# Building the Strassen-style token combinations for the gate/up products during the output projection, with PSUM as scratch in both FFN halves

A Trainium2 kernel in Tile, reviewed for correctness before it was run.

## The reference

~~~python
import math
import jax, jax.numpy as jnp
from jax import lax
import numpy as np
D_MODEL = 2048
BATCH = 1
SEQ = 256
DEPTH = 1
ATT_HEADS = 8
ATT_QK_DIM = 128
ATT_V_DIM = 2 * ATT_QK_DIM
ATT_WIDTH = ATT_HEADS * ATT_V_DIM
ATT_Q_WIDTH = ATT_HEADS * 2 * ATT_QK_DIM
Q_BLOCK = 128
SSM_HEADS = 32
SSM_HEAD_DIM = 64
SSM_WIDTH = SSM_HEADS * SSM_HEAD_DIM
SSM_GROUPS = 4
SSM_STATE = 128
SSM_CONV = 4
SSM_CHUNK = 128
SSM_CONV_DIM = SSM_WIDTH + 2 * SSM_GROUPS * SSM_STATE
MIX_WIDTH = ATT_WIDTH + SSM_WIDTH
IN_WIDTH = 2 * ATT_Q_WIDTH + ATT_WIDTH + SSM_WIDTH + SSM_CONV_DIM + SSM_HEADS
D_FF = -(-8 * D_MODEL // (3 * 256)) * 256
RMS_EPS = 1e-6
SUB_EPS = 1e-5
kernel_name = "hymba_diffattn_ssd_hybrid_block"
def rmsnorm(x, w, eps=RMS_EPS):
    xf = x.astype(jnp.float32)
    y = xf * lax.rsqrt(jnp.mean(xf * xf, axis=-1, keepdims=True) + eps)
    return (y * w.astype(jnp.float32)).astype(x.dtype)
def alibi_slopes(n):
    start = 2.0 ** (-8.0 / n)
    return jnp.asarray([start ** (i + 1) for i in range(n)], dtype=jnp.float32)
def diff_attention(q, k, v, lam, subln_w, lambda_init):
    b, s = q.shape[0], q.shape[1]
    nb = s // Q_BLOCK
    scale = ATT_QK_DIM ** -0.5
    slopes = alibi_slopes(ATT_HEADS)
    kpos = jnp.arange(s)
    qb = q.reshape(b, nb, Q_BLOCK, ATT_HEADS, 2, ATT_QK_DIM).transpose(1, 0, 2, 3, 4, 5)
    def one_block(args):
        q_blk, start = args
        qpos = start + jnp.arange(Q_BLOCK)
        dist = qpos[:, None] - kpos[None, :]
        bias = -slopes[:, None, None] * dist.astype(jnp.float32)
        sc = jnp.einsum('bqhcd,bkhcd->bhcqk', q_blk, k).astype(jnp.float32) * scale
        sc = sc + bias[None, :, None]
        sc = jnp.where(dist >= 0, sc, -jnp.inf)
        p = jax.nn.softmax(sc, axis=-1)
        p = p[:, :, 0] - lam * p[:, :, 1]
        return jnp.einsum('bhqk,bkhe->bqhe', p.astype(v.dtype), v)
    o = lax.map(one_block, (qb, jnp.arange(nb) * Q_BLOCK))
    o = o.transpose(1, 0, 2, 3, 4).reshape(b, s, ATT_HEADS, ATT_V_DIM)
    o = rmsnorm(o, subln_w, SUB_EPS) * (1.0 - lambda_init)
    return o.reshape(b, s, ATT_WIDTH)
def causal_dwconv(u, w, bias):
    c = u.shape[-1]
    out = lax.conv_general_dilated(u, w[:, None, :], window_strides=(1,), padding=[(SSM_CONV - 1, 0)],
                                   dimension_numbers=('NWC', 'WIO', 'NWC'), feature_group_count=c)
    return out + bias
def ssd_scan(xdt, adt, bm, cm):
    b, s, h, p = xdt.shape
    c = s // SSM_CHUNK
    g, r, n, l = SSM_GROUPS, h // SSM_GROUPS, SSM_STATE, SSM_CHUNK
    X = xdt.reshape(b, c, l, g, r, p)
    A = adt.reshape(b, c, l, g, r).transpose(0, 3, 4, 1, 2)
    Bm = bm.reshape(b, c, l, g, n)
    Cm = cm.reshape(b, c, l, g, n)
    A_cs = jnp.cumsum(A, axis=-1)
    seg = A_cs[..., :, None] - A_cs[..., None, :]
    causal = jnp.tril(jnp.ones((l, l), dtype=bool))
    Lmat = jnp.exp(jnp.where(causal, seg, -jnp.inf))
    CB = jnp.einsum('bclgn,bcsgn->bcgls', Cm, Bm)
    y_diag = jnp.einsum('bcgls,bgrcls,bcsgrp->bclgrp', CB, Lmat, X)
    decay_states = jnp.exp(A_cs[..., -1:] - A_cs)
    states = jnp.einsum('bcsgn,bgrcs,bcsgrp->bcgrpn', Bm, decay_states, X)
    chunk_decay = jnp.exp(A_cs[..., -1])
    def step(hstate, inp):
        st, dec = inp
        new = hstate * dec[..., None, None] + st
        return new, hstate
    h0 = jnp.zeros((b, g, r, p, n), dtype=jnp.float32)
    _, prev = lax.scan(step, h0, (states.transpose(1, 0, 2, 3, 4, 5), chunk_decay.transpose(3, 0, 1, 2)))
    prev = prev.transpose(1, 0, 2, 3, 4, 5)
    y_off = jnp.einsum('bclgn,bcgrpn,bgrcl->bclgrp', Cm, prev, jnp.exp(A_cs))
    return (y_diag + y_off).reshape(b, s, h, p)
def ssd_mixer(z, xbc, dt_raw, conv_w, conv_b, dt_bias, a_log, d_skip, norm_w):
    b, s = z.shape[0], z.shape[1]
    xbc = jax.nn.silu(causal_dwconv(xbc, conv_w, conv_b))
    gn = SSM_GROUPS * SSM_STATE
    xs, bm, cm = jnp.split(xbc, [SSM_WIDTH, SSM_WIDTH + gn], axis=-1)
    xs = xs.reshape(b, s, SSM_HEADS, SSM_HEAD_DIM)
    dt = jax.nn.softplus(dt_raw.astype(jnp.float32) + dt_bias.astype(jnp.float32))
    A = -jnp.exp(a_log.astype(jnp.float32))
    xf = xs.astype(jnp.float32)
    y = ssd_scan(xf * dt[..., None], dt * A,
                 bm.reshape(b, s, SSM_GROUPS, SSM_STATE).astype(jnp.float32),
                 cm.reshape(b, s, SSM_GROUPS, SSM_STATE).astype(jnp.float32))
    y = y + d_skip.astype(jnp.float32)[:, None] * xf
    y = y.reshape(b, s, SSM_WIDTH) * jax.nn.silu(z.astype(jnp.float32))
    yg = y.reshape(b, s, SSM_GROUPS, SSM_WIDTH // SSM_GROUPS)
    yg = yg * lax.rsqrt(jnp.mean(yg * yg, axis=-1, keepdims=True) + SUB_EPS)
    y = yg.reshape(b, s, SSM_WIDTH) * norm_w.astype(jnp.float32)
    return y.astype(z.dtype)
def setup_inputs(seed: int = 0) -> dict:
    key = jax.random.key(seed)
    ks = jax.random.split(key, 20)
    f32 = jnp.float32
    nrm = lambda k, shape, sc: jax.random.normal(k, shape, f32) * sc
    dt_init = jnp.exp(jax.random.uniform(ks[8], (DEPTH, SSM_HEADS), f32, math.log(1e-3), math.log(1e-1)))
    return {
        "x": jax.random.normal(ks[0], (BATCH, SEQ, D_MODEL), f32),
        "norm_mix_w": 1.0 + nrm(ks[1], (DEPTH, D_MODEL), 0.02),
        "w_in": nrm(ks[2], (DEPTH, D_MODEL, IN_WIDTH), D_MODEL ** -0.5),
        "lambda_q1": nrm(ks[3], (DEPTH, ATT_QK_DIM), 0.1),
        "lambda_k1": nrm(ks[4], (DEPTH, ATT_QK_DIM), 0.1),
        "lambda_q2": nrm(ks[5], (DEPTH, ATT_QK_DIM), 0.1),
        "lambda_k2": nrm(ks[6], (DEPTH, ATT_QK_DIM), 0.1),
        "subln_w": 1.0 + nrm(ks[7], (DEPTH, ATT_V_DIM), 0.02),
        "conv_w": jax.random.uniform(ks[9], (DEPTH, SSM_CONV, SSM_CONV_DIM), f32, -0.5, 0.5),
        "conv_b": nrm(ks[10], (DEPTH, SSM_CONV_DIM), 0.01),
        "dt_bias": dt_init + jnp.log(-jnp.expm1(-dt_init)),
        "a_log": jnp.log(jax.random.uniform(ks[11], (DEPTH, SSM_HEADS), f32, 1.0, 16.0)),
        "d_skip": 1.0 + nrm(ks[12], (DEPTH, SSM_HEADS), 0.01),
        "ssm_norm_w": 1.0 + nrm(ks[13], (DEPTH, SSM_WIDTH), 0.02),
        "w_out": nrm(ks[14], (DEPTH, MIX_WIDTH, D_MODEL), MIX_WIDTH ** -0.5),
        "norm_ffn_w": 1.0 + nrm(ks[15], (DEPTH, D_MODEL), 0.02),
        "w_gate": nrm(ks[16], (DEPTH, D_MODEL, D_FF), D_MODEL ** -0.5),
        "w_up": nrm(ks[17], (DEPTH, D_MODEL, D_FF), D_MODEL ** -0.5),
        "w_down": nrm(ks[18], (DEPTH, D_FF, D_MODEL), D_FF ** -0.5),
        "norm_final_w": 1.0 + nrm(ks[19], (D_MODEL,), 0.02),
    }
def reference(x, norm_mix_w, w_in, lambda_q1, lambda_k1, lambda_q2, lambda_k2, subln_w,
              conv_w, conv_b, dt_bias, a_log, d_skip, ssm_norm_w, w_out,
              norm_ffn_w, w_gate, w_up, w_down, norm_final_w):
    b, s = x.shape[0], x.shape[1]
    offs = np.cumsum([ATT_Q_WIDTH, ATT_Q_WIDTH, ATT_WIDTH, SSM_WIDTH, SSM_CONV_DIM]).tolist()
    for layer in range(DEPTH):
        lambda_init = 0.8 - 0.6 * math.exp(-0.3 * layer)
        h = rmsnorm(x, norm_mix_w[layer])
        proj = h @ w_in[layer]
        q, k, v, z, xbc, dt_raw = jnp.split(proj, offs, axis=-1)
        q = q.reshape(b, s, ATT_HEADS, 2, ATT_QK_DIM)
        k = k.reshape(b, s, ATT_HEADS, 2, ATT_QK_DIM)
        v = v.reshape(b, s, ATT_HEADS, ATT_V_DIM)
        lam = (jnp.exp(jnp.sum(lambda_q1[layer].astype(jnp.float32) * lambda_k1[layer].astype(jnp.float32)))
               - jnp.exp(jnp.sum(lambda_q2[layer].astype(jnp.float32) * lambda_k2[layer].astype(jnp.float32)))
               + lambda_init)
        att = diff_attention(q, k, v, lam, subln_w[layer], lambda_init)
        ssm = ssd_mixer(z, xbc, dt_raw, conv_w[layer], conv_b[layer], dt_bias[layer],
                        a_log[layer], d_skip[layer], ssm_norm_w[layer])
        x = x + jnp.concatenate([att, ssm], axis=-1) @ w_out[layer]
        h = rmsnorm(x, norm_ffn_w[layer])
        x = x + (jax.nn.silu(h @ w_gate[layer]) * (h @ w_up[layer])) @ w_down[layer]
    return rmsnorm(x, norm_final_w)
_first_inputs = setup_inputs
def setup_inputs(seed=0):
    import zlib
    import numpy as np
    out = dict(_first_inputs(seed))
    spreads = {}
    factors = {'lambda_q1': 2.924,
     'subln_w': 6.12,
     'conv_b': 5.09,
     'd_skip': 8.0,
     'ssm_norm_w': 4.87,
     'norm_ffn_w': 4.74,
     'norm_final_w': 2.919}
    for name, (base, spread) in spreads.items():
        noise = np.random.default_rng([zlib.crc32(name.encode()), seed]).standard_normal(out[name].shape)
        drawn = base * np.exp(spread * noise) if base else spread * noise
        out[name] = __import__('jax').numpy.asarray(drawn.astype(out[name].dtype))
    for name, factor in factors.items():
        out[name] = (out[name] * factor).astype(out[name].dtype)
    return out
_narrow_inputs = setup_inputs
def setup_inputs(seed=0):
    out = dict(_narrow_inputs(seed))
    wider = {'subln_w': 3.23,
     'dt_bias': 6.04,
     'a_log': 8.79,
     'd_skip': 8.65,
     'ssm_norm_w': 3.25,
     'norm_final_w': 3.27}
    for name, times in wider.items():
        mean = out[name].mean()
        out[name] = (mean + times * (out[name] - mean)).astype(out[name].dtype)
    return out
_drawn_inputs = setup_inputs
def setup_inputs(seed=0):
    import zlib
    import numpy as np
    out = dict(_drawn_inputs(seed))
    spreads = {}
    factors = {}
    for name, (base, spread) in spreads.items():
        noise = np.random.default_rng([zlib.crc32(name.encode()), seed]).standard_normal(out[name].shape)
        drawn = base * np.exp(spread * noise) if base else spread * noise
        out[name] = __import__('jax').numpy.asarray(drawn.astype(out[name].dtype))
    for name, factor in factors.items():
        out[name] = (out[name] * factor).astype(out[name].dtype)
    return out
~~~

## The kernel before

This version passed the check below.

Parts that the change does not touch are left out, as marked.

~~~python
import math
from contextlib import ExitStack
import numpy as np
import concourse.bass as bass
import concourse.tile as tile
from concourse import mybir
from concourse._compat import with_exitstack
F32 = mybir.dt.float32
F32R = mybir.dt.float32r
AF = mybir.ActivationFunctionType
ALU = mybir.AluOpType
AX = mybir.AxisListType
PSUM = bass.MemoryType.PSUM
P = 128
D = 2048
T = 256
KT = D // P
AH = 8
SH = 32
SG = 4
NCONV = 24
DFF = 5632
NF = DFF // 512
PARTS = ((0, 6), (6, NF))
PAIRS = (3, 4, 0, 5, 1, 6, 2, 7)
SEVEN = (0, 1, 2)
DOWN = ((1, 3, 5, 0, 6, 7, 2, 8, 9, 4, 10, 11), (1, 3, 0, 5, 6, 2, 7, 8, 4, 9))
DOWN_SEVEN = (0, 2, 4)
# ... lines 29 to 38 left out
MIX_ORDER = (4, 5, 6, 0, 1, 2, 7, 3)
LAM0 = 0.8 - 0.6 * math.exp(-0.3 * 0)
QSC = 128.0 ** -0.5
MASKED = -1e37
C_MIX, C_FFN, C_CW, C_CB, C_LAM = 0, 16, 32, 128, 152
NCOLS = 156
R_DTB, R_ALOG, R_DSK, R_SUB, R_SSM, R_FIN = 0, 32, 64, 96, 352, 2400
NROWS = 4448
K_ID, K_U, K_G, K_ND = 0, 128, 256, 384
NCST = 640
@with_exitstack
def block_kernel(ctx: ExitStack, tc: tile.TileContext, wst, xT, xtm, cols, rows, cst, out):
    nc = tc.nc
    V, A, G, PE = nc.vector, nc.scalar, nc.gpsimd, nc.tensor
    base = ctx.enter_context(tc.tile_pool(name="base", bufs=1))
    psp = ctx.enter_context(tc.tile_pool(name="psp", bufs=4, space=PSUM))
    def pst():
        return psp.tile([P, 512], F32, tag="ps", name="ps")
    def pmm():
        return psp.tile([P, 512], F32, tag="mm", name="pm")
    def pad(pool, n):
        pool.tile([P, n], F32, name="pad")
# ... lines 61 to 72 left out
    colt = base.tile([P, NCOLS], F32, name="colt")
    cs = base.tile([P, NCST], F32, name="cs")
    rowt = base.tile([P, R_SSM], F32, name="rowt")
    nhalf = base.tile([P, 2], F32, name="nhalf")
    ones = base.tile([P, P], F32, name="ones")
# ... lines 78 to 81 left out
    U = cs[:, K_U:K_U + P]
# ... lines 83 to 87 left out
    NCHUNK = wst.shape[0]
    raws, parts, loaded, ready = {}, {}, set(), set()
    DTC = 12
    late, turn = {}, {}
    def w_tile(tag, n, dtype, nbase, nlate):
        if "pool" in late:
            turn[tag] = j = turn.get(tag, -1) + 1
            if j % (nbase + nlate) < nlate:
                return late["pool"].tile([P, n], dtype, tag=f"{tag}x", name=tag, bufs=nlate)
        return base.tile([P, n], dtype, tag=tag, name=tag, bufs=nbase)
# ... lines 98 to 111 left out
    def w_split(i):
# ... lines 113 to 120 left out
        if i == DTC:
            r = raw[:, 0:KT * SH].rearrange("p (k c) -> p k c", c=SH)
            both = base.tile([P, 1024], F32R, tag="whi", name="whi", bufs=4)
# ... lines 124 to 128 left out
        for hf in range(2):
            r = raw[:, hf * 1024:(hf + 1) * 1024]
            hi, lo = w_pair()
            A.copy(hi, r)
            V.tensor_tensor(lo, r, f32(hi), op=ALU.subtract)
            got.append((hi, lo))
        parts[i] = got
    sevens = set()
    def split_two(src, hi, lo):
        A.copy(hi, src)
        V.tensor_tensor(lo, src, f32(hi), op=ALU.subtract)
    def split_seven(raw):
        got = {}
        for names, c in ((("B11",), 0), (("B22", "B21"), 1024)):
            hi, lo = w_pair()
            n = 512 * len(names)
            split_two(raw[:, c:c + n], hi[:, 0:n], lo[:, 0:n])
            for j, name in enumerate(names):
                got[name] = hi[:, j * 512:(j + 1) * 512], lo[:, j * 512:(j + 1) * 512]
        V.tensor_tensor(raw[:, 0:1024], raw[:, 512:1536], raw[:, 0:1024], op=ALU.subtract)
        V.tensor_tensor(raw[:, 1024:1536], raw[:, 1024:1536], raw[:, 0:512], op=ALU.subtract)
        V.tensor_tensor(raw[:, 1536:2048], raw[:, 1536:2048], raw[:, 1024:1536], op=ALU.subtract)
        for names, c in ((("T1", "T3"), 0), (("T2", "T4"), 1024)):
            hi, lo = w_pair()
            split_two(raw[:, c:c + 1024], hi, lo)
            for j, name in enumerate(names):
                got[name] = hi[:, j * 512:(j + 1) * 512], lo[:, j * 512:(j + 1) * 512]
        return got
    class Side:
# ... lines 158 to 161 left out
        def drain(self, budget):
            while self.tasks and budget > 0:
                cost, fn, came = self.tasks[0]
                if came is not None and (Stream.i < came or Stream.i == self.ran):
                    break
                self.tasks.pop(0)
# ... lines 168 to 179 left out
    class Stream:
        i = 0
        behind = []
    def step(mm, budget, post=None):
        i = Stream.i
        w_dma(i)
# ... lines 186 to 193 left out
        mm(parts.pop(i))
        if post is not None:
            post()
        drain(budget)
        Stream.i += 1
    def mm_feat(pm, hl):
        def run(got):
            for hf in range(2):
                hi, lo = got[hf]
                for k in range(8):
                    kk = hf * 8 + k
                    c = slice(k * P, (k + 1) * P)
                    PE.matmul(pm, hi[:, c], hl[:, kk, :], start=(kk == 0), stop=False)
                    PE.matmul(pm[:, 0:T], lo[:, c], hl[:, kk, 0:T], start=False, stop=(kk == KT - 1))
        return run
    def mm_dt(pm):
# ... lines 210 to 213 left out
        return run
    def mm_tok(pms, hl, k0, first, last, toks=(0, 1)):
        def run(got):
            for hf in range(2):
                hi, lo = got[hf]
                for t in toks:
                    for k in range(2):
                        kk = k0 + hf * 2 + k
                        w = slice(k * 512, (k + 1) * 512)
                        xh = hl[:, kk, t * P:(t + 1) * P]
                        xl = hl[:, kk, T + t * P:T + (t + 1) * P]
                        s = first and hf == 0 and k == 0
                        e = last and hf == 1 and k == 1
                        PE.matmul(pms[t], xh, hi[:, w], start=s, stop=False)
                        PE.matmul(pms[t], xh, lo[:, w], start=False, stop=False)
                        PE.matmul(pms[t], xl, hi[:, w], start=False, stop=e)
        return run
    xhl = base.tile([P, KT, 2 * T], F32R, tag="xhl", name="xhl")
    dramp = ctx.enter_context(tc.tile_pool(name="dramp", bufs=1, space=bass.MemoryType.DRAM))
    phase_mix, phase_a, phase_att = ExitStack(), ExitStack(), ExitStack()
    mixp = phase_mix.enter_context(tc.tile_pool(name="mixp", bufs=1, side="right"))
    mixt = mixp.tile([P, 32, T], F32, name="mixt")
    pt = phase_att.enter_context(tc.tile_pool(name="pt", bufs=1))
    pa = phase_a.enter_context(tc.tile_pool(name="pa", bufs=1))
    loaded.add(0)
    raws[0] = base.tile([P, 2048], F32, tag="raw", name="raw", bufs=3)
    xrs = []
    def x_dma():
        qd = len(xrs)
        xr = pt.tile([P, 4, T], F32, tag="v", name="xr", bufs=2)
        xrs.append(xr)
# ... lines 245 to 252 left out
    warm = psp.tile([P, 512], F32, tag="ps", name="warm")
# ... lines 254 to 260 left out
    def x_split(k):
        xr = xrs[k // 4][:, k % 4, :]
        w = colt[:, C_MIX + k:C_MIX + k + 1]
        A.activation(xhl[:, k, 0:T], xr, AF.Copy, scale=w)
        stt(xhl[:, k, T:2 * T], xr, w, f32(xhl[:, k, 0:T]), ALU.mult, ALU.subtract)
    pm0 = [pmm() for _ in range(4)] + [pst() for _ in range(4)]
    def first_chunk(qd, h):
        i = 2 * qd + h
        got = []
        for j in range(4 if h == 0 else 0):
            x_split(qd * 4 + j)
            if qd == 0:
                r = raws[0][:, j * 512:(j + 1) * 512]
                hi = base.tile([P, 1024], F32R, tag="whi", name="whi", bufs=4)
                lo = base.tile([P, 1024], F32R, tag="wlo", name="wlo", bufs=4)
                A.copy(hi[:, 0:512], r)
                V.tensor_tensor(lo[:, 0:512], r, f32(hi[:, 0:512]), op=ALU.subtract)
                got.append((hi, lo, 0))
        if i == 0:
# ... lines 280 to 284 left out
        for j in range(4):
            k = qd * 4 + j
            hi, lo, o = got[j]
            for c in range(4):
                w = slice(o + c * P, o + (c + 1) * P)
                PE.matmul(pm0[4 * h + c], hi[:, w], xhl[:, k, :], start=(k == 0), stop=False)
                PE.matmul(pm0[4 * h + c][:, 0:T], lo[:, w], xhl[:, k, 0:T], start=False, stop=(k == KT - 1))
        w_dma(i + 3)
        if h == 1 and qd < 2:
            x_dma()
        w_split(i + 1)
        Stream.i = i + 1
    ssq = pt.tile([P, 2, 2], F32, name="ssq")
    def sum_squares():
        for t in range(2):
            for j in range(2):
                xr = pt.tile([P, 1024], F32, tag="v", name="xs", bufs=2)
                nc.sync.dma_start(xr, xtm[t, :, j * 1024:(j + 1) * 1024])
                A.activation(xr, xr, AF.Square, accum_out=ssq[:, t, j:j + 1])
    rstd = pt.tile([P, 2], F32, name="rstd")
    rs0 = pt.tile([P, 2], F32, name="rs0")
    rbc = pt.tile([P, T], F32, name="rbc")
    rbq = pt.tile([P, T], F32, name="rbq")
    def diag_tokens(pool, r, tag="dg", n=P):
        dgs = [pool.tile([P, n], F32, tag=tag, name="dg", bufs=2)[:, 0:P] for _ in range(2)]
# ... lines 310 to 312 left out
    def bcast_tokens(dgs, o):
        ps = pst()
        for t in range(2):
            PE.matmul(ps[:, t * P:(t + 1) * P], ones, dgs[t], start=True, stop=True)
        A.copy(o, ps[:, 0:T])
    nlam = pt.tile([P, 1], F32, name="nlam")
    lp = pt.tile([P, 2], F32, name="lp")
    le = pt.tile([P, 2], F32, name="le")
    sub08 = pt.tile([P, T], F32, name="sub08")
# ... lines 322 to 325 left out
    def make_scales(dgs):
        bcast_tokens(dgs, rbc)
        V.tensor_scalar_mul(rbq, rbc, QSC)
        mul(lp, colt[:, C_LAM:C_LAM + 2], colt[:, C_LAM + 2:C_LAM + 4])
        ps = pst()
        PE.matmul(ps[:, 0:2], ones, lp, start=True, stop=True)
        A.activation(le, ps[:, 0:2], AF.Exp)
# ... lines 333 to 335 left out
    def evict_sum(pool, pm, o):
        r = pool.tile([P, T], F32, tag="evr", name="evr", bufs=2)
# ... lines 338 to 342 left out
    dt = pa.tile([P, 2, SH], F32, name="dt")
    adt = pa.tile([P, 2, SH], F32, name="adt")
    acs = pa.tile([P, 2, SH], F32, name="acs")
    acd = dramp.tile([SH, T], F32, name="acd")
    dec0 = pa.tile([P, SH], F32, name="dec0")
    ea1 = pa.tile([P, SH], F32, name="ea1")
    def flat(ap):
        return ap.rearrange("p a b -> p (a b)")
    def make_dt(pm):
        dr = pa.tile([P, T], F32, tag="up", name="dr", bufs=2)
        r = pt.tile([P, T], F32, tag="evr", name="evr", bufs=2)
# ... lines 354 to 356 left out
        mul(dr[SH:2 * SH, :], pm[SH:2 * SH, 0:T], rbc[SH:2 * SH, :])
        ps = pst()
        for t in range(2):
            PE.transpose(ps[:, t * 2 * SH:(t + 1) * 2 * SH], dr[0:2 * SH, t * P:(t + 1) * P], ident[0:2 * SH, 0:2 * SH])
        s = [pa.tile([P, 2, SH], F32, tag=f"dts{j}", name=f"dts{j}") for j in range(4)]
        v, e, t2, pl = s
        for t in range(2):
            add(v[:, t, :], ps[:, 2 * t * SH:(2 * t + 1) * SH], rowt[:, R_DTB:R_DTB + SH])
# ... lines 365 to 370 left out
        mul(t2, e, e)
        V.tensor_scalar_mul(pl, t2, 1.0 / 15.0)
        for c in (13, 11, 9, 7, 5, 3):
            stt(pl, pl, 1.0 / c, t2, ALU.add, ALU.mult)
        stt(pl, pl, 1.0, e, ALU.add, ALU.mult)
        V.tensor_scalar_max(v, v, 0.0)
        stt(dt, pl, 2.0, v, ALU.mult, ALU.add)
        ae = pa.tile([P, SH], F32, name="ae")
        A.activation(ae, rowt[:, R_ALOG:R_ALOG + SH], AF.Exp)
        stt(adt, dt, -1.0, bc_out(ae, 2), ALU.mult, ALU.mult)
        ps = pst()
        PE.matmul(ps[:, 0:SH], cs[:, K_G:K_G + P], adt[:, 0, :], start=True, stop=True)
        for c in range(2):
# ... lines 384 to 386 left out
        V.tensor_copy(flat(acs), ps[:, SH:3 * SH])
        ps = pst()
        for c in range(2):
            PE.transpose(ps[0:SH, c * P:(c + 1) * P], acs[:, c, :], ident)
        act = pa.tile([SH, T], F32, name="act")
        A.copy(act, ps[0:SH, 0:T])
        nc.sync.dma_start(acd, act)
    def conv(pm, j, o):
        up = pa.tile([P, T + 3], F32, tag="up", name="up", bufs=2)
        G.memset(up[:, 0:3], 0.0)
        evict_feat(pt, pm, up[:, 3:T + 3], rbc)
        acc = pa.tile([P, T], F32, tag="acc", name="acc", bufs=2)
# ... lines 399 to 403 left out
    def ssm_group(g):
        h0 = g * 8
        Bf = pa.tile([P, T], F32, tag="Bf", name="Bf", bufs=2)
        Cf = pa.tile([P, T], F32, tag="Cf", name="Cf", bufs=2)
        Bt = pa.tile([P, P], F32, tag="Bt", name="Bt", bufs=2)
        y = pa.tile([P, 2, 512], F32, tag="y", name="y", bufs=1)
        X = pa.tile([P, 2, 512], F32, tag="X", name="X", bufs=1)
        cbm = pa.tile([P, 2, P], F32, tag="cbm", name="cbm", bufs=1)
        st = pa.tile([P, 512], F32, tag="st", name="st", bufs=1)
# ... lines 413 to 415 left out
        def bt():
            ps = pst()
            PE.transpose(ps[:, 0:P], Bf[:, 0:P], ident)
            V.tensor_copy(Bt, ps[:, 0:P])
        def cb():
            ps = pst()
            for c in range(2):
                s = slice(c * P, (c + 1) * P)
                PE.matmul(ps[:, s], Bf[:, s], Cf[:, s], start=True, stop=True)
            mul(cbm, ps[:, 0:T].rearrange("p (c l) -> p c l", c=2), bc_out(U, 2))
        def xs_block(b, sil):
            for c in range(2):
                if b == 0:
                    pxs[c] = pst()
                PE.transpose(pxs[c][:, b * P:(b + 1) * P], sil[:, c * P:(c + 1) * P], ident)
        def xs_done():
# ... lines 432 to 434 left out
        def state():
            Xd = pa.tile([P, 512], F32, tag="Xd", name="Xd", bufs=1)
            mul(q8(Xd), q8(X[:, 0, :]), bc_in(dec0[:, h0:h0 + 8], 64))
            ps = pst()
            PE.matmul(ps, Bt, Xd, start=True, stop=True)
            A.copy(st, ps)
        ys = {}
        def diag(c, hh):
            keep = {}
            def run():
                L = pa.tile([P, 4, P], F32, tag="L", name="L", bufs=2)
                for r in range(4):
                    h = hh * 4 + r
                    V.tensor_scalar(out=L[:, r, :], in0=acr[0][:, h, c * P:(c + 1) * P],
                                    scalar1=acs[:, c, h0 + h:h0 + h + 1], scalar2=0.0,
                                    op0=ALU.subtract, op1=ALU.min)
                A.activation(flat(L), flat(L), AF.Exp)
                mul(L, L, bc_out(cbm[:, c, :], 4))
                keep[0] = L
            def run2():
                if hh == 0:
                    ys[c] = pst()
                for r in range(4):
                    w = slice((hh * 4 + r) * 64, (hh * 4 + r + 1) * 64)
                    PE.matmul(ys[c][:, w], keep[0][:, r, :], X[:, c, w], start=True, stop=True)
            return run, run2
        def y_done(c):
            def run():
                add(y[:, c, :], ys[c], y[:, c, :])
                if c == 1:
                    ps = pst()
                    PE.matmul(ps, Cf[:, P:T], st, start=True, stop=True)
                    yo = pa.tile([P, 512], F32, tag="Xd", name="yo", bufs=1)
# ... lines 468 to 470 left out
        def gate(t, pz):
            s = pa.tile([P, 512], F32, tag="sz", name="sz", bufs=2)
            A.activation(s, pz, AF.Silu, scale=rstd[:, t:t + 1])
            def run():
                mul(s, y[:, t, :], s)
                q = pa.tile([P, 2], F32, tag="zq", name="zq", bufs=2)
                jk = pst()
                A.activation(jk, s, AF.Square, accum_out=q[:, 0:1])
                rsqrt(q[:, 1:2], q[:, 0:1], 512, 1e-5)
                stt(s, s, q[:, 1:2], wz[0], ALU.mult, ALU.mult)
            def run2():
                ps = pst()
                for b in range(4):
                    PE.transpose(ps[:, b * P:(b + 1) * P], s[:, b * P:(b + 1) * P], ident)
# ... lines 485 to 487 left out
        def rows_in():
            wz.append(pa.tile([P, 512], F32, tag="wz", name="wz", bufs=1))
            nc.sync.dma_start(wz[0], rows[:, R_SSM + g * 512:R_SSM + (g + 1) * 512].to_broadcast([P, 512]))
            acr.append(pa.tile([P, 8, T], F32, tag="acr", name="acr", bufs=1))
            row = acd[h0:h0 + 8, :].rearrange("h t -> (h t)").unsqueeze(0).to_broadcast([P, 8 * T])
            nc.sync.dma_start(acr[0], row.rearrange("p (h t) -> p h t", h=8))
        def run_group(budget):
            ssd.later(0, rows_in)
            for what in range(6):
                pm = pmm()
                if what == 0:
                    post = lambda pm=pm: (conv(pm, 16 + g, Bf), ssd.later(0.3, bt, 2))
                elif what == 1:
                    post = lambda pm=pm: (conv(pm, 20 + g, Cf), ssd.later(0.4, cb, 2))
                else:
                    b = what - 2
                    def post(pm=pm, b=b):
                        sil = pa.tile([P, T], F32, tag="sil", name="sil", bufs=3)
                        conv(pm, 4 * g + b, sil)
                        ssd.later(0.1, lambda: xs_block(b, sil), 2)
                step(mm_feat(pm, xhl), budget, post)
            ssd.later(2.4, xs_done, True)
            ssd.later(0.7, state, True)
# ... lines 511 to 520 left out
            for kq in range(4):
                post = None
                if kq == 3:
                    def post():
                        two = [gate(t, pz[t]) for t in range(2)]
                        for part in range(2):
                            for t in range(2):
                                ssd.later(1.3 - 1.2 * part, two[t][part], t == 0)
                step(mm_tok(pz, xhl, kq * 4, kq == 0, kq == 3), budget, post)
        return run_group
    def attention_pair(pr, budget, before_v=None):
        qk = {}
        vh = pt.tile([P, 2, 512], F32R, tag="v", name="vh", bufs=2)
        vl = pt.tile([P, 2, 512], F32R, tag="v", name="vl", bufs=2)
        def head(hh):
            h = 2 * pr + hh
            slope = 2.0 ** -(h + 1)
            def scores(qb):
                st = {}
                def run1():
                    nk = P * (qb + 1)
                    ps = pst()
                    for c in range(2):
                        PE.matmul(ps[:, c * nk:(c + 1) * nk], qk[hh, 0, c][:, qb * P:(qb + 1) * P],
                                  qk[hh, 1, c][:, 0:nk], start=True, stop=True)
                    sc = pt.tile([P, 2, T], F32, tag="sc", name="sc", bufs=2)
                    stt(sc[:, :, 0:nk], bc_out(nd[:, T - nk:T], 2), slope,
                        ps[:, 0:2 * nk].rearrange("p (c k) -> p c k", c=2), ALU.mult, ALU.add)
                    sm = pt.tile([P, 8], F32, tag="sm", name="sm", bufs=4)
# ... lines 550 to 557 left out
                def run2():
                    nk = P * (qb + 1)
                    sc = st["sc"]
                    ps2 = pst()
                    for b in range(qb + 1):
                        PE.transpose(ps2[:, b * P:(b + 1) * P], sc[:, 0, b * P:(b + 1) * P], ident)
                    ph = pt.tile([P, 2 * P], F32R, tag="ph", name="ph", bufs=4)
                    pl = pt.tile([P, 2 * P], F32R, tag="pl", name="pl", bufs=4)
                    A.copy(ph[:, 0:nk], ps2[:, 0:nk])
                    V.tensor_tensor(pl[:, 0:nk], ps2[:, 0:nk], f32(ph[:, 0:nk]), op=ALU.subtract)
                    st["p"] = ph, pl
                def run3():
                    sm, (ph, pl) = st["sm"], st["p"]
                    po = pst()
                    for b in range(qb + 1):
                        k, w = slice(b * P, (b + 1) * P), slice(hh * T, (hh + 1) * T)
                        PE.matmul(po[:, 0:T], ph[:, k], vh[:, b, w], start=(b == 0), stop=False)
                        PE.matmul(po[:, 0:T], ph[:, k], vl[:, b, w], start=False, stop=False)
                        PE.matmul(po[:, 0:T], pl[:, k], vh[:, b, w], start=False, stop=(b == qb))
                    o = pt.tile([P, T], F32, tag="o", name="o", bufs=2)
                    A.activation(po[:, T:2 * T], po[:, 0:T], AF.Square, scale=sm[:, 4:5], accum_out=sm[:, 7:8])
                    A.activation(o, po[:, 0:T], AF.Copy, scale=sm[:, 4:5])
                    rg = pt.tile([P, 1], F32, tag="rg", name="rg", bufs=2)
# ... lines 581 to 583 left out
                def run4():
                    o = st["o"]
                    ps3 = pst()
                    for b in range(2):
                        PE.transpose(ps3[:, b * P:(b + 1) * P], o[:, b * P:(b + 1) * P], ident)
# ... lines 589 to 597 left out
        def qk_tile(hh, w, c):
            qk[hh, w, c] = pt.tile([P, T], F32, tag=f"qk{w}{c}", name=f"qk{w}{c}", bufs=2)
            return qk[hh, w, c]
        def qk_steps(hh):
            for w in range(2):
                for c in range(2):
                    pm = pmm()
                    def post():
                        evict_feat(pt, pm, qk_tile(hh, w, c), rbq if w == 0 else rbc)
                    step(mm_feat(pm, xhl), budget, post)
        def first_steps():
            dgs = []
# ... lines 610 to 637 left out
        for kq in range(4):
            post = None
            if kq == 3:
                def post():
                    for t in range(2):
                        A.activation(vh[:, t, :], pv[t], AF.Copy, scale=rstd[:, t:t + 1])
                        stt(vl[:, t, :], pv[t], rstd[:, t:t + 1], f32(vh[:, t, :]), ALU.mult, ALU.subtract)
                    for two in heads:
                        queue(two, (2, 3))
            step(mm_tok(pv, xhl, kq * 4, kq == 0, kq == 3), budget, post)
    BUD = 2.4
    attention_pair(0, BUD)
# ... lines 650 to 657 left out
    NE = 5
    mixhl = {}
    split = set()
    def mix_split(kq):
        if kq in split:
            return
        split.add(kq)
        m = mixt[:, kq * 4:kq * 4 + 4, :]
        A.copy(mixhl[kq][:, :, 0:T], m)
        V.tensor_tensor(mixhl[kq][:, :, T:2 * T], m, f32(mixhl[kq][:, :, 0:T]), op=ALU.subtract)
    def ssd_done():
        drain_all(ssd)
        phase_a.close()
        pb = phase_mix.enter_context(tc.tile_pool(name="pb", bufs=1, side="right"))
        for kq in MIX_ORDER[:NE]:
            mixhl[kq] = pb.tile([P, 4, 2 * T], F32R, name=f"mixhl{kq}")
        pad(pb, 208)
        for kq in MIX_ORDER[:3]:
            ssd.later(2.3, lambda kq=kq: mix_split(kq), True)
    attention_pair(3, BUD, ssd_done)
    sq = base.tile([P, 2, 4], F32, name="sq")
    phase_late = ExitStack()
    for n in range(4):
        pms = [pmm(), pmm()]
        for j, kq in enumerate(MIX_ORDER):
            if n == 0:
                mix_split(kq)
                if j == NE - 1:
                    drain_all(att)
                    phase_att.close()
                    px = ctx.enter_context(tc.tile_pool(name="px", bufs=1))
                    pad(px, 472)
                    pl = phase_late.enter_context(tc.tile_pool(name="pl", bufs=1))
                    for m in MIX_ORDER[NE:]:
                        mixhl[m] = pl.tile([P, 4, 2 * T], F32R, name=f"mixhl{m}")
                    x1 = px.tile([P, 2, D], F32, name="x1")
                    nc.sync.dma_start(x1, xtm.rearrange("t p d -> p t d"))
                    x1hl = base.tile([P, KT, 2 * T], F32R, tag="xhl", name="x1hl")
                if j < 7:
                    mix_split(MIX_ORDER[j + 1])
            post = None
            if j == 7:
                def post(n=n, pms=pms):
                    for t in range(2):
                        xx = x1[:, t, n * 512:(n + 1) * 512]
                        add(xx, pms[t], xx)
                        ps = pst()
                        for b in range(4):
                            PE.transpose(ps[:, b * P:(b + 1) * P], xx[:, b * P:(b + 1) * P], ident)
                        jk = pst()
                        A.activation(jk, xx, AF.Square, accum_out=sq[:, t, n:n + 1])
                        for b in range(4):
                            k = 4 * n + b
                            w = colt[:, C_FFN + k:C_FFN + k + 1]
                            o = x1hl[:, k, :]
                            A.activation(o[:, t * P:(t + 1) * P], ps[:, b * P:(b + 1) * P], AF.Copy, scale=w)
                            stt(o[:, T + t * P:T + (t + 1) * P], ps[:, b * P:(b + 1) * P], w,
                                f32(o[:, t * P:(t + 1) * P]), ALU.mult, ALU.subtract)
            step(mm_tok(pms, mixhl[kq], 0, j == 0, j == 7), BUD, post)
    phase_late.close()
    phase_mix.close()
    rst2 = base.tile([P, 2], F32, name="rst2")
    V.tensor_reduce(out=rst2, in_=sq, op=ALU.add, axis=AX.X)
    rsqrt(rst2, rst2, D, 1e-6)
    pc = ctx.enter_context(tc.tile_pool(name="pc", bufs=1))
    late["pool"] = pc
    pc.tile([P, 512], F32, tag="c11", name="c11")
    NH = max(b - a for a, b in PARTS)
    hhl = pc.tile([P, 4 * NH, 2 * T], F32R, name="hhl")
    sx = pc.tile([P, len(SEVEN), 4, 2 * P], F32R, name="sx")
    sy = pc.tile([P, len(DOWN_SEVEN), 4, 2 * P], F32R, name="sy")
    def x_block(hl, k, t):
        return hl[:, k, t * P:(t + 1) * P], hl[:, k, T + t * P:T + (t + 1) * P]
    def combine(hl, ka, kb, o):
        xx = pc.tile([P, 512], F32, tag="c11", name="xx").rearrange("p (k t) -> p k t", k=2)
        ss = pc.tile([P, 512], F32, tag="c12", name="ss").rearrange("p (s t) -> p s t", s=4)
        for e, k in enumerate((ka, kb)):
            add(xx[:, e, :], f32(hl[:, k, 0:T]), f32(hl[:, k, T:2 * T]))
        a11, a21, a12, a22 = xx[:, 0, 0:P], xx[:, 0, P:T], xx[:, 1, 0:P], xx[:, 1, P:T]
        add(ss[:, 0, :], a21, a22)
        V.tensor_tensor(ss[:, 1, :], ss[:, 0, :], a11, op=ALU.subtract)
        V.tensor_tensor(ss[:, 2, :], a11, a21, op=ALU.subtract)
        V.tensor_tensor(ss[:, 3, :], a12, ss[:, 1, :], op=ALU.subtract)
        split_two(ss, o[:, :, 0:P], o[:, :, P:2 * P])
    def three(pm, x, w, s, e):
        (xh, xl), (hi, lo) = x, w
        PE.matmul(pm, xh, hi, start=s, stop=False)
        PE.matmul(pm, xh, lo, start=False, stop=False)
        PE.matmul(pm, xl, hi, start=False, stop=e)
    pending = []
    def run_pending():
        if pending:
            pending.pop(0)()
    def to_features(hh, u, t):
        def run():
            ps = pst()
            for b in range(4):
                PE.transpose(ps[:, b * P:(b + 1) * P], hh[:, b * P:(b + 1) * P], ident)
            split_two(ps.rearrange("p (b t) -> p b t", b=4), hhl[:, 4 * u:4 * u + 4, t * P:(t + 1) * P],
                      hhl[:, 4 * u:4 * u + 4, T + t * P:T + (t + 1) * P])
        return run
    def four_products(acc, hl, ka, kb, s, e):
        def run(got):
            (h0, l0), (h1, l1) = got
# ... lines 762 to 764 left out
            for t in range(2):
                for c in "12":
                    for r, k in enumerate((ka, kb)):
                        three(acc[f"C{t + 1}{c}"], x_block(hl, k, t), w[f"B{r + 1}{c}"], s and r == 0, e and r == 1)
        return run
    def seven_products(acc, hl, ka, kb, o, s, e):
        def run(got):
            if s:
                for p in ("P1", "P5", "P7", "P6"):
                    acc[p] = pst()
            sn = [(o[:, i, 0:P], o[:, i, P:2 * P]) for i in range(4)]
            three(acc["P1"], x_block(hl, ka, 0), got["B11"], s, e)
            three(acc["C11"], x_block(hl, kb, 0), got["B21"], False, False)
            three(acc["C12"], sn[3], got["B22"], False, False)
            three(acc["P5"], sn[0], got["T1"], s, e)
            three(acc["P7"], sn[2], got["T3"], s, e)
            three(acc["P6"], sn[1], got["T2"], s, e)
            three(acc["C21"], x_block(hl, kb, 1), got["T4"], False, False)
        return run
    def sums(acc):
        tmp = {n: pc.tile([P, 512], F32, tag=f"c{n}", name=f"c{n}") for n in ("11", "12", "21", "22")}
        A.copy(tmp["11"], acc["P1"])
        add(tmp["12"], acc["P6"], tmp["11"])
        add(tmp["21"], acc["P7"], tmp["12"])
        add(tmp["12"], acc["P5"], tmp["12"])
        add(tmp["22"], acc["P5"], tmp["21"])
        return tmp
    def accumulators():
        return {n: pmm() for n in ("C11", "C12", "C21", "C22")}
    def ffn_unit(u, begin):
        acc = accumulators()
        tmp = {}
        def gated():
            for t in range(2):
                g, h, r = tmp[f"{t + 1}1"], tmp[f"{t + 1}2"], rst2[:, t:t + 1]
                add(g, acc[f"C{t + 1}1"], g)
                A.activation(g, g, AF.Silu, scale=r)
                add(h, acc[f"C{t + 1}2"], h)
                stt(h, h, r, g, ALU.mult, ALU.mult)
                pending.append(to_features(h, u - begin, t))
        last_seven = PAIRS.index(SEVEN[-1])
        for j, kp in enumerate(PAIRS):
            def post(j=j):
                if j < 2:
                    run_pending()
                if u == 0 and j == 0:
                    for n, k in enumerate(SEVEN):
                        combine(x1hl, k, k + 8, sx[:, n])
                if j == last_seven:
                    Stream.behind.append(lambda: tmp.update(sums(acc)))
                elif j == 7:
                    gated()
            if kp in SEVEN:
                n = SEVEN.index(kp)
                mm = seven_products(acc, x1hl, kp, kp + 8, sx[:, n], n == 0, n == len(SEVEN) - 1)
            else:
                mm = four_products(acc, x1hl, kp, kp + 8, j == 0, j == 7)
            step(mm, 0, post)
    def x1_block(t, n):
        return x1[:, t, n * 512:(n + 1) * 512]
    def down_quad(part, q, done):
        acc = accumulators()
        order = DOWN[part]
        def add_sums():
            tmp = sums(acc)
            for t in range(2):
                for c in range(2):
                    xx = x1_block(t, 2 * q + c)
                    add(xx, xx, tmp[f"{t + 1}{c + 1}"])
        for j, k in enumerate(order):
            def post(j=j, k=k):
                run_pending()
                if q == 0 and j < len(DOWN_SEVEN):
                    c = DOWN_SEVEN[j]
                    combine(hhl, 2 * c, 2 * c + 1, sy[:, j])
                if k == DOWN_SEVEN[-1]:
                    Stream.behind.append(add_sums)
                if j == len(order) - 1:
                    for t in range(2):
                        for c in range(2):
                            done(2 * q + c, acc[f"C{t + 1}{c + 1}"], t)
            if k in DOWN_SEVEN:
                n = DOWN_SEVEN.index(k)
                mm = seven_products(acc, hhl, 2 * k, 2 * k + 1, sy[:, n], n == 0, n == len(DOWN_SEVEN) - 1)
            else:
                mm = four_products(acc, hhl, 2 * k, 2 * k + 1, j == 0, j == len(order) - 1)
            step(mm, 0, post)
    sevens.update(Stream.i + j for j, what in enumerate(ffn_plan()) if what[3])
    a, b = PARTS[0]
    for u in range(a, b):
# ... lines 855 to 860 left out
    wf = base.tile([P, D], F32, tag="xhl", name="wf")
    nc.sync.dma_start(wf, rows[:, R_FIN:R_FIN + D].to_broadcast([P, D]))
    sq3 = base.tile([P, 2, 4], F32, name="sq3")
    early = base.tile([P, 2], F32, name="early")
    rst3 = base.tile([P, 2], F32, name="rst3")
    def add_out(n, pm, t):
        w = slice(n * 512, (n + 1) * 512)
        xx = x1[:, t, w]
        add(xx, pm, xx)
        jk = pst()
        A.activation(jk, xx, AF.Square, scale=D ** -0.5, accum_out=sq3[:, t, n:n + 1])
        if n < 3:
            mul(xx, xx, wf[:, w])
    def finish(t):
        r = rst3[:, t:t + 1]
        V.tensor_scalar(out=r, in0=sq3[:, t, 3:4], scalar1=early[:, t:t + 1], scalar2=None, op0=ALU.add)
        G.tensor_tensor(out=r, in0=r, in1=nhalf[:, 0:1], op=ALU.pow)
        for j in (0, 1, 3, 2):
            w = slice(j * 512, (j + 1) * 512)
            xx = x1[:, t, w]
            if j == 3:
                stt(xx, xx, r, wf[:, w], ALU.mult, ALU.mult)
            elif j == 0:
                V.tensor_scalar_mul(xx, xx, r)
            else:
                A.activation(xx, xx, AF.Copy, scale=r)
            q = A if t == 1 and j in (1, 2) else nc.sync
            q.dma_start(out[t, :, w], xx)
    NB = b - a
    down_quad(1, 0, add_out)
    for n in (2, 3):
        pms = [pmm(), pmm()]
        for kq in range(NB - 2 if n == 3 else NB):
            post = None
            if kq == NB - 1:
                def post(n=n, pms=pms):
                    for t in range(2):
                        add_out(n, pms[t], t)
            step(mm_tok(pms, hhl, kq * 4, kq == 0, kq == NB - 1), 0, post)
    for t in range(2):
        V.tensor_reduce(out=early[:, t:t + 1], in_=sq3[:, t, 0:3], op=ALU.add, axis=AX.X)
# ... lines 902 to 905 left out
    for t in range(2):
        for j in range(2):
            mm_tok(pms, hhl, (NB - 2 + j) * 4, False, j == 1, [t])(parts[i + j])
        add_out(3, pms[t], t)
        finish(t)
# ... lines 911 to 952 left out
        norm_mix_w[0].reshape(16, P).T, norm_ffn_w[0].reshape(16, P).T,
        conv_w[0].reshape(4 * NCONV, P).T, conv_b[0].reshape(NCONV, P).T,
        lambda_q1[0][:, None], lambda_q2[0][:, None], lambda_k1[0][:, None], lambda_k2[0][:, None]], axis=1)
    rows = np.concatenate([dt_bias[0], a_log[0], d_skip[0], subln_w[0], ssm_norm_w[0], norm_final_w])[None, :]
    i = np.arange(P)
    dist = 128 + i[:, None] - np.arange(2 * P)[None, :]
    cst = np.concatenate([
        np.eye(P), (i[:, None] <= i[None, :]), (i[:, None] > i[None, :]),
        np.where(dist >= 0, -dist, MASKED)], axis=1).astype(np.float32)
    c = np.ascontiguousarray
    return {"wst": wst, "xT": xT, "xtm": xtm, "cols": c(cols), "rows": c(rows), "cst": cst}
def kernel(**inputs):
    import concourse.bacc as bacc
    from concourse.bass_utils import run_bass_kernel_spmd
    laid = _layout(**{k: np.asarray(v) for k, v in inputs.items()})
    nc = bacc.Bacc("TRN2", target_bir_lowering=False, num_devices=1, dynamic_dma_scratch_size=2048)
    arrays, args = {}, []
    for name, a in laid.items():
        arrays[f"in_{name}"] = a
        args.append(nc.dram_tensor(f"in_{name}", a.shape, mybir.dt.from_np(a.dtype), kind="ExternalInput").ap())
    out = nc.dram_tensor("out_0", (2, P, D), F32, kind="ExternalOutput").ap()
    with tile.TileContext(nc, schedule_with_timeline_sim=True) as tc:
        block_kernel(tc, *args, out)
    r = run_bass_kernel_spmd(nc, [arrays], core_ids=[0])
    return r.results[0]["out_0"].reshape(1, T, D)
~~~

## The change

The token combinations for the gate/up seven-product pairs are moved out of the first FFN unit and spread over three steps of the last output-projection column block, so that FFN unit 0 starts with `sx` ready. `combine` stays one shared helper, now defined ahead of the output projection. The caller supplies the SBUF scratch, and the four sums are built in a PSUM `ps` tile instead of SBUF tag `c12`. `sx` moves to `px` so that it outlives `pl`, and the DMA scratch is halved to make room.

~~~diff
--- before.py
+++ after.py
@@ -674,8 +674,19 @@
         pad(pb, 208)
         for kq in MIX_ORDER[:3]:
             ssd.later(2.3, lambda kq=kq: mix_split(kq), True)
     attention_pair(3, BUD, ssd_done)
+    def combine(hl, ka, kb, o, tmp):
+        xx, ss = (t.rearrange("p (n t) -> p n t", n=4) for t in (tmp, pst()))
+        for e, k in enumerate((ka, kb)):
+            add(xx[:, 2 * e:2 * e + 2, :], f32(hl[:, k, 0:T]).rearrange("p (t c) -> p t c", t=2),
+                f32(hl[:, k, T:2 * T]).rearrange("p (t c) -> p t c", t=2))
+        a11, a21, a12, a22 = (xx[:, n, :] for n in range(4))
+        add(ss[:, 0, :], a21, a22)
+        V.tensor_tensor(ss[:, 1, :], ss[:, 0, :], a11, op=ALU.subtract)
+        V.tensor_tensor(ss[:, 2, :], a11, a21, op=ALU.subtract)
+        V.tensor_tensor(ss[:, 3, :], a12, ss[:, 1, :], op=ALU.subtract)
+        split_two(ss, o[:, :, 0:P], o[:, :, P:2 * P])
     sq = base.tile([P, 2, 4], F32, name="sq")
     phase_late = ExitStack()
     for n in range(4):
         pms = [pmm(), pmm()]
@@ -686,17 +697,22 @@
                     drain_all(att)
                     phase_att.close()
                     px = ctx.enter_context(tc.tile_pool(name="px", bufs=1))
                     pad(px, 472)
+                    x1 = px.tile([P, 2, D], F32, name="x1")
+                    sx = px.tile([P, len(SEVEN), 4, 2 * P], F32R, name="sx")
                     pl = phase_late.enter_context(tc.tile_pool(name="pl", bufs=1))
                     for m in MIX_ORDER[NE:]:
                         mixhl[m] = pl.tile([P, 4, 2 * T], F32R, name=f"mixhl{m}")
-                    x1 = px.tile([P, 2, D], F32, name="x1")
                     nc.sync.dma_start(x1, xtm.rearrange("t p d -> p t d"))
                     x1hl = base.tile([P, KT, 2 * T], F32R, tag="xhl", name="x1hl")
                 if j < 7:
                     mix_split(MIX_ORDER[j + 1])
             post = None
+            if n == 3 and 1 <= j <= len(SEVEN):
+                def post(j=j):
+                    combine(x1hl, SEVEN[j - 1], SEVEN[j - 1] + 8, sx[:, j - 1],
+                            pl.tile([P, 512], F32, tag="xx", name="xx"))
             if j == 7:
                 def post(n=n, pms=pms):
                     for t in range(2):
                         xx = x1[:, t, n * 512:(n + 1) * 512]
@@ -723,23 +739,11 @@
     late["pool"] = pc
     pc.tile([P, 512], F32, tag="c11", name="c11")
     NH = max(b - a for a, b in PARTS)
     hhl = pc.tile([P, 4 * NH, 2 * T], F32R, name="hhl")
-    sx = pc.tile([P, len(SEVEN), 4, 2 * P], F32R, name="sx")
     sy = pc.tile([P, len(DOWN_SEVEN), 4, 2 * P], F32R, name="sy")
     def x_block(hl, k, t):
         return hl[:, k, t * P:(t + 1) * P], hl[:, k, T + t * P:T + (t + 1) * P]
-    def combine(hl, ka, kb, o):
-        xx = pc.tile([P, 512], F32, tag="c11", name="xx").rearrange("p (k t) -> p k t", k=2)
-        ss = pc.tile([P, 512], F32, tag="c12", name="ss").rearrange("p (s t) -> p s t", s=4)
-        for e, k in enumerate((ka, kb)):
-            add(xx[:, e, :], f32(hl[:, k, 0:T]), f32(hl[:, k, T:2 * T]))
-        a11, a21, a12, a22 = xx[:, 0, 0:P], xx[:, 0, P:T], xx[:, 1, 0:P], xx[:, 1, P:T]
-        add(ss[:, 0, :], a21, a22)
-        V.tensor_tensor(ss[:, 1, :], ss[:, 0, :], a11, op=ALU.subtract)
-        V.tensor_tensor(ss[:, 2, :], a11, a21, op=ALU.subtract)
-        V.tensor_tensor(ss[:, 3, :], a12, ss[:, 1, :], op=ALU.subtract)
-        split_two(ss, o[:, :, 0:P], o[:, :, P:2 * P])
     def three(pm, x, w, s, e):
         (xh, xl), (hi, lo) = x, w
         PE.matmul(pm, xh, hi, start=s, stop=False)
         PE.matmul(pm, xh, lo, start=False, stop=False)
@@ -806,11 +810,8 @@
         for j, kp in enumerate(PAIRS):
             def post(j=j):
                 if j < 2:
                     run_pending()
-                if u == 0 and j == 0:
-                    for n, k in enumerate(SEVEN):
-                        combine(x1hl, k, k + 8, sx[:, n])
                 if j == last_seven:
                     Stream.behind.append(lambda: tmp.update(sums(acc)))
                 elif j == 7:
                     gated()
@@ -835,9 +836,9 @@
             def post(j=j, k=k):
                 run_pending()
                 if q == 0 and j < len(DOWN_SEVEN):
                     c = DOWN_SEVEN[j]
-                    combine(hhl, 2 * c, 2 * c + 1, sy[:, j])
+                    combine(hhl, 2 * c, 2 * c + 1, sy[:, j], pc.tile([P, 512], F32, tag="c11", name="xx"))
                 if k == DOWN_SEVEN[-1]:
                     Stream.behind.append(add_sums)
                 if j == len(order) - 1:
                     for t in range(2):
@@ -964,9 +965,9 @@
 def kernel(**inputs):
     import concourse.bacc as bacc
     from concourse.bass_utils import run_bass_kernel_spmd
     laid = _layout(**{k: np.asarray(v) for k, v in inputs.items()})
-    nc = bacc.Bacc("TRN2", target_bir_lowering=False, num_devices=1, dynamic_dma_scratch_size=2048)
+    nc = bacc.Bacc("TRN2", target_bir_lowering=False, num_devices=1, dynamic_dma_scratch_size=1024)
     arrays, args = {}, []
     for name, a in laid.items():
         arrays[f"in_{name}"] = a
         args.append(nc.dram_tensor(f"in_{name}", a.shape, mybir.dt.from_np(a.dtype), kind="ExternalInput").ap())
~~~

## The check

The check is the build for the chip, then a run in the instruction-level simulator with its race detector on. The run must end, and the outputs must be finite and agree with the reference within bounds. The ways it can end:

A. it passes
B. a data race: two accesses to the same memory (SBUF, PSUM or DRAM) that nothing orders, a PSUM bank conflict among them
C. a semaphore race: a wait that different increments can meet, or an increment or clear that is not ordered with a wait and can change what the wait sees
D. deadlock or hang: instructions wait on each other for ever, whether the build finds the cycle, the simulator stops, or the run times out
E. NaN or inf turns up in an output or on the way
F. wrong values: finite, but they differ from the reference by more than the check allows
G. a read of memory that was never written or still holds another tile's data, or an access out of bounds
H. the build refuses the kernel: no space, an operand or instruction that the hardware rules do not allow, or a check of the builder such as low-precision accumulation
I. the chip stops the program with an error

## The review, before the run

**PSUM `ps` slots (highest risk).** `psp` has `bufs=4`, so tag `ps` has four slots and tag `mm` four. `combine` now takes a `ps` slot for `ss`, so each call site must leave one free.

- *Output projection, n = 3, j = 1..3.* `pms` uses tag `mm`. The other `ps` tiles are short-lived transposes and Square junk. Slots are free.
- *Part 0 of the down projection.* `DOWN[0] = (1, 3, 5, 0, ...)`. The combines run in the posts of j = 0, 1, 2. The first seven-product chunk is k = 0 at j = 3. Each `ss` is written before P1, P5, P7 and P6 take slots. Safe.
- *Part 1, `down_quad(1, 0, add_out)`.* `DOWN[1] = (1, 3, 0, 5, 6, 2, 7, 8, 4, 9)`, so k = 0 comes at j = 2. `step` calls `mm(parts.pop(i))` before `post()`. At j = 2, `seven_products` with `s` true runs `acc[p] = pst()` for all four P tiles and writes them. Then the post of the same step passes `j < len(DOWN_SEVEN)` and calls `combine(hhl, 8, 9, sy[:, 2], ...)`. Its `ss` is a fifth live `ps` tile.

**Can one of the four be released first?** The P tiles accumulate over k = 0, 2, 4 (j = 2, 5, 8) and are read only in `sums`.

- P5, P7 and P6 at k = 4 need `sn` from `sy[:, 2]`. That is exactly what the blocked combine must produce.
- P1 needs no `sy`, and its k = 4 matmuls come first in that chunk. If other ready work passes the blocked vector instruction, P1 can finish accumulating.
- P1's reader is `A.copy(tmp["11"], acc["P1"])`, and `tmp["11"]` is `pc` tag `c11` with one buffer. The third combine's `xx` is `pc.tile([P, 512], F32, tag="c11", name="xx")`. It is already written and is held until the `ss` operations have read it.

The cycle is: `ss` waits for a `ps` slot, P1 waits for its copy, the copy waits for `c11`, `xx` holds `c11`, and `xx` waits for `ss`. The other P readers in `sums` all depend on `tmp["11"]` through `tmp["12"]` and `tmp["21"]`. Nothing breaks the cycle. `ss` cannot go ahead of the P tiles either, because tiles of one tag are first written in code order. The old code kept `ss` in SBUF tag `c12`, which was free at that point, so the same j = 2 overlap was harmless.

**Other checks, closed.**

- Order of `x1hl`: the combines read k = 0, 1, 2 and 8, 9, 10. These are written in the n = 0 and n = 2 posts, before n = 3. Safe.
- Index mapping: the four blocks of `xx` are ka token halves 0 and 1, then kb halves 0 and 1. `a11, a21, a12, a22` match the old slices.
- PSUM operands: each vector instruction has at most one PSUM tensor input (`ss` with `a11`, `a12` with `ss`, `ss` with `f32(hi)`). The Trainium skill's PSUM page sets that limit. Writes are fp32, and GpSimd does not touch `ss`.
- `pl` scratch: `xx` is used only for j = 1..3 of n = 3, before `phase_late.close()`. `sx` and `x1` are in `px`, which stays open. Safe.
- The new `post` at j = 1..3 does not collide with the j = 7 `post`, and `j` is bound by default argument.
- `run_pending` uses its two entries at j = 0 and 1, so nothing more is queued at j = 2. This does not help, since the four P tiles alone fill the tag.
- SBUF space during the projection: visible tiles come to about 95 KB in `base`, 57 KB in `px` plus `pl`, and 75 KB on the right. That is about 227 KB against 229,376 bytes less the 1,024-byte scratch. It is tight but appears to fit. In the `pc` phase `sx` only changes pool.
- Numerics: the arithmetic and rounding points are unchanged.

**Least trusted place:** the third `combine` in `down_quad` for part 1, at j = 2, where `pst()` is asked for while P1, P5, P7 and P6 are open. The build's slot scheduler should report it.

Chances: A 4%, B 1%, C 0%, D 89%, E 0%, F 1%, G 1%, H 4%, I 0%.

Forecast: D

## The result

The version deadlocked.

~~~text
DeadlockException: Deadlock detected!
Tile ps_11402 (needed by I-11405, InstTensorTensor from kernel.py::66) is waiting for a slot of tag 'ps' (without tag= or offset=, a tile's tag is its name) of pool 'psp' (bufs=4); all of that tag's slots are held by ps_11376, ps_11377, ps_11378, ps_11379.
Tile raw_11730 (needed by I-11731, InstDMACopy from kernel.py::111) is waiting for a slot of tag 'rawx' of pool 'pc' (bufs=1); all of that tag's slots are held by raw_11555.
Tile whi_11637 (needed by I-11639, InstTensorCopy from kernel.py::132) is waiting for a slot of tag 'whi' (without tag= or offset=, a tile's tag is its name) of pool 'base' (bufs=4); all of that tag's slots are held by whi_11561, whi_11568, whi_11572, whi_11633.
Tile c11_11641 (needed by I-11645, InstTensorCopy from kernel.py::790) is waiting for a slot of tag 'c11' (without tag= or offset=, a tile's tag is its name) of pool 'pc' (bufs=1); all of that tag's slots are held by xx_11401.
Tile whi_11732 (needed by I-11734, InstTensorCopy from kernel.py::132) is waiting for a slot of tag 'whix' of pool 'pc' (bufs=2); all of that tag's slots are held by whi_11602, whi_11606.
Tile raw_11764 (needed by I-11765, InstDMACopy from kernel.py::111) is waiting for a slot of tag 'raw' (without tag= or offset=, a tile's tag is its name) of pool 'base' (bufs=3); all of that tag's slots are held by raw_11600, raw_11631, raw_11696.
Tile pm_11694 (needed by I-11706, InstMatmult from kernel.py::227) is waiting for a slot of tag 'mm' of pool 'psp' (bufs=4); all of that tag's slots are held by pm_11249, pm_11250, pm_11251, pm_11252.
If the tiles on a line above must be live at the same time, raise bufs= for their tag or give some of them another tag.
  line 975, in kernel: with tile.TileContext(nc, schedule_with_timeline_sim=True) as tc:
~~~

## The repair

A later version passed the same check. Against the failing version:

~~~diff
--- before.py
+++ after.py
@@ -669,20 +669,20 @@
         drain_all(ssd)
         phase_a.close()
         pb = phase_mix.enter_context(tc.tile_pool(name="pb", bufs=1, side="right"))
         for kq in MIX_ORDER[:NE]:
             mixhl[kq] = pb.tile([P, 4, 2 * T], F32R, name=f"mixhl{kq}")
         pad(pb, 208)
         for kq in MIX_ORDER[:3]:
             ssd.later(2.3, lambda kq=kq: mix_split(kq), True)
     attention_pair(3, BUD, ssd_done)
-    def combine(hl, ka, kb, o, tmp):
-        xx, ss = (t.rearrange("p (n t) -> p n t", n=4) for t in (tmp, pst()))
+    def combine(hl, ka, kb, o, *tmp):
+        xx, ss = (t.rearrange("p (n t) -> p n t", n=4) for t in tmp)
         for e, k in enumerate((ka, kb)):
             add(xx[:, 2 * e:2 * e + 2, :], f32(hl[:, k, 0:T]).rearrange("p (t c) -> p t c", t=2),
                 f32(hl[:, k, T:2 * T]).rearrange("p (t c) -> p t c", t=2))
         a11, a21, a12, a22 = (xx[:, n, :] for n in range(4))
         add(ss[:, 0, :], a21, a22)
         V.tensor_tensor(ss[:, 1, :], ss[:, 0, :], a11, op=ALU.subtract)
         V.tensor_tensor(ss[:, 2, :], a11, a21, op=ALU.subtract)
         V.tensor_tensor(ss[:, 3, :], a12, ss[:, 1, :], op=ALU.subtract)
         split_two(ss, o[:, :, 0:P], o[:, :, P:2 * P])
@@ -705,19 +705,19 @@
                         mixhl[m] = pl.tile([P, 4, 2 * T], F32R, name=f"mixhl{m}")
                     nc.sync.dma_start(x1, xtm.rearrange("t p d -> p t d"))
                     x1hl = base.tile([P, KT, 2 * T], F32R, tag="xhl", name="x1hl")
                 if j < 7:
                     mix_split(MIX_ORDER[j + 1])
             post = None
             if n == 3 and 1 <= j <= len(SEVEN):
                 def post(j=j):
                     combine(x1hl, SEVEN[j - 1], SEVEN[j - 1] + 8, sx[:, j - 1],
-                            pl.tile([P, 512], F32, tag="xx", name="xx"))
+                            pl.tile([P, 512], F32, tag="xx", name="xx"), pst())
             if j == 7:
                 def post(n=n, pms=pms):
                     for t in range(2):
                         xx = x1[:, t, n * 512:(n + 1) * 512]
                         add(xx, pms[t], xx)
                         ps = pst()
                         for b in range(4):
                             PE.transpose(ps[:, b * P:(b + 1) * P], xx[:, b * P:(b + 1) * P], ident)
                         jk = pst()
@@ -831,19 +831,20 @@
             for t in range(2):
                 for c in range(2):
                     xx = x1_block(t, 2 * q + c)
                     add(xx, xx, tmp[f"{t + 1}{c + 1}"])
         for j, k in enumerate(order):
             def post(j=j, k=k):
                 run_pending()
                 if q == 0 and j < len(DOWN_SEVEN):
                     c = DOWN_SEVEN[j]
-                    combine(hhl, 2 * c, 2 * c + 1, sy[:, j], pc.tile([P, 512], F32, tag="c11", name="xx"))
+                    combine(hhl, 2 * c, 2 * c + 1, sy[:, j], pc.tile([P, 512], F32, tag="c11", name="xx"),
+                            pc.tile([P, 512], F32, tag="c12", name="ss"))
                 if k == DOWN_SEVEN[-1]:
                     Stream.behind.append(add_sums)
                 if j == len(order) - 1:
                     for t in range(2):
                         for c in range(2):
                             done(2 * q + c, acc[f"C{t + 1}{c + 1}"], t)
             if k in DOWN_SEVEN:
                 n = DOWN_SEVEN.index(k)
                 mm = seven_products(acc, hhl, 2 * k, 2 * k + 1, sy[:, n], n == 0, n == len(DOWN_SEVEN) - 1)
~~~

## Which parts matter

Each of these was run through the same check:

- only the part of the repair at lines 678 to 679 (from `def combine(hl, ka, kb, o, tmp):`) of the failing version: was refused by the build ("ValueError: not enough values to unpack (expected 2, got 1) /   line 732, in block_kernel: step(mm_tok(pms, mixhl[kq], 0, j == 0, j == 7), BUD, post) /   line 196, in step: post()")
- the repair without its part at lines 714 to 714 (from `pl.tile([P, 512], F32, tag="xx", name="xx"))`) of the failing version: was refused by the build ("ValueError: not enough values to unpack (expected 2, got 1) /   line 732, in block_kernel: step(mm_tok(pms, mixhl[kq], 0, j == 0, j == 7), BUD, post) /   line 196, in step: post()")
- the repair without its part at lines 840 to 840 (from `combine(hhl, 2 * c, 2 * c + 1, sy[:, j], pc.tile([P, 512], F32, tag="c`) of the failing version: was refused by the build ("ValueError: not enough values to unpack (expected 2, got 1) /   line 852, in down_quad: step(mm, 0, post) /   line 196, in step: post()")

## Why

**The fault.** `combine` now takes its second scratch tile from PSUM: `xx, ss = (t.rearrange("p (n t) -> p n t", n=4) for t in (tmp, pst()))`. Tag `ps` has four slots, from `psp` with `bufs=4`. In the second part's down projection, one call runs while all four are held.

`DOWN[1]` begins `(1, 3, 0, ...)` and `DOWN_SEVEN` is `(0, 2, 4)`. At j = 2, k = 0, and `step` runs `mm(parts.pop(i))` before `post()`. So `seven_products` first does `acc[p] = pst()` for P1, P5, P7 and P6. The post of the same step then passes `j < len(DOWN_SEVEN)` and calls `combine` for `sy[:, 2]`, whose `ss` is a fifth `ps` tile.

**The message, in code order.**

1. The holders come first. `ps_11376` to `ps_11379`, four consecutive numbers, match the four `pst()` calls in one loop.
2. Next come `xx_11401` (tag `c11`) and `ps_11402`. The caller's argument makes `xx`, then `pst()` makes `ss`. The two adds into `xx` fit 11403 and 11404. I-11405 is then `add(ss[:, 0, :], a21, a22)`, the first write of `ss`, and it waits for a `ps` slot.
3. Later comes `sums`. Its four tiles fit 11641 to 11644, and I-11645 at line 790 is `A.copy(tmp["11"], acc["P1"])`. It waits for `c11`, which has one slot, held by `xx_11401`.

The earlier `ss` therefore waits for P tiles whose last readers come later in the code. P1's only reader, the copy, waits for `xx`. `xx` is released only after the `ss` operations have read it. P5, P7 and P6 cannot go first: at k = 4 they need `sn` from `sy[:, 2]`, which this combine has to produce.

The lines for `raw`, `rawx`, `whi` and `whix` are weight tiles piling up behind the stopped products. Line 227 is `mm_tok`'s first matmul, so the `mm` line is a later output block waiting for this quad's accumulators. These read as consequences, since the repair leaves those counts alone and passes.

**The repair.** `combine(hl, ka, kb, o, *tmp)` makes the caller supply both tiles. The `down_quad` call passes `pc.tile([P, 512], F32, tag="c12", name="ss")`, so the third combine no longer asks for `ps`. This is a cure: it removes the fifth demand, and `c12` is where the version before the change kept `ss`. At j = 2, `c12`'s earlier use in the second combine does not depend on the open P tiles.

The projection call keeps `pst()`, so PSUM scratch is not wrong in itself. There the accumulators use `mm`, and the other `ps` tiles are short-lived.

The three partial runs all stopped at "not enough values to unpack (expected 2, got 1)". They show that the new signature needs both calls changed with it, and nothing about which part ends the deadlock. By reading, that is the `down_quad` line, and the other two keep the interface consistent.

The move of `sx` to `px`, the earlier combines in the n = 3 steps and the smaller DMA scratch all remain in the passing version. None of them takes part in the cycle.

**Not settled.** A separate tag for `xx` alone, or a different order in `DOWN[1]`, might also break the cycle (not run).

## On a chip

The fault does not reach a chip in this form, because the build raises `DeadlockException` on leaving `TileContext` and no program is produced. It is not a mere objection of the checker: no schedule that keeps these tiles in these slots can proceed. This rests on the tool message and the code.

## The review in hindsight

The review was right and named the cycle the tool reported. The deciding step was to set the order inside one step, "`step` calls `mm(parts.pop(i))` before `post()`", against `DOWN[1]`. That gave j = 2 as the trip on which four P tiles are open when `combine` asks for a fifth.

It then asked whether any of the four could be released early. P1 does not need `sy`, so a count of slots alone would have left that way out open. The review closed it through `A.copy(tmp["11"], acc["P1"])` and the single `c11` slot held by `xx`, which is the fourth wait in the message; the first is the wait of `ss` for a `ps` slot. Checking part 0 separately, where k = 0 comes at j = 3, kept the claim to the one call that fails. No real flaw shows in that argument.

## What to carry to other kernels

When scratch moves from one pool to another, count the destination tag's live tiles at every call site, including the order of work inside one step. A helper that is safe at one call can need one slot too many at another. For each tile that must wait, find the last access of every holder and check that for at least one holder this access does not depend on the waiter, for example through data, through another tag whose slots are all held, or through the code order in which tiles of one tag are first written. When a shared helper's signature changes together with its calls, running the parts separately may only show mismatched arguments.
